# A change to a kernel

A Trainium2 kernel in raw Bass. Each change is traced through the code before it is run; then its result is given, and at the end why.

## The inputs

From the reference program:

~~~python
D_MODEL = 1024
BATCH = 1
SEQ = 512
DEPTH = 1
N_MIXERS = 2
N_HYENA_LAYERS = (DEPTH + N_MIXERS - 1) // N_MIXERS
N_NA_LAYERS = DEPTH // N_MIXERS
GRID_W = 64
RMS_EPS = 1e-6
HY_SHORT_CONV = 3
HY_EMB_DIM = 33
HY_N_BANDS = (HY_EMB_DIM - 1) // 2
HY_FILTER_WIDTH = 64
HY_FAST_DECAY_PCT = 0.3
HY_SLOW_DECAY_PCT = 1.5
HY_DECAY_TARGET = 1e-2
NA_HEADS = 16
NA_HEAD_DIM = D_MODEL // NA_HEADS
NA_KH = 8
NA_KW = 16
FFN_HIDDEN = -(-8 * D_MODEL // (3 * 256)) * 256
DEPTH_2 = 2
CHUNK = 64
N_MEM = 256
A_GROUPS = 4
A_GROUP_DIM = 128
A_WIDTH = A_GROUPS * A_GROUP_DIM
A_BLOCK = 128
FOX_HEADS = 8
FOX_HEAD_DIM = 64
FOX_WIDTH = FOX_HEADS * FOX_HEAD_DIM
Q_BLOCK = 128
POOL_WINDOWS = (2, 4, 8, 16)
POOL_GROUP_DIM = 128
POOL_WIDTH = len(POOL_WINDOWS) * POOL_GROUP_DIM
CONV_WIDTH = 512
CONV_K = 3
MIX_WIDTH = 1024
EVEN_IN = 2 * A_WIDTH + 3 * FOX_WIDTH + FOX_HEADS
ODD_IN = POOL_WIDTH + 3 * CONV_WIDTH
XA_HEADS = 4
XA_HEAD_DIM = 128
XA_WIDTH = XA_HEADS * XA_HEAD_DIM
def setup_inputs(seed=0):
    out = dict(first_inputs(seed))
    for name, value in second_inputs(seed + 1).items():
        if name != "x":
            out[name + "_2"] = value
    return out
def setup_inputs(seed=0):
    import zlib
    import numpy as np
    out = dict(_drawn_inputs(seed))
    spreads = {}
    factors = {'norm_ffn': 2.74,
     'hy_f_b1': 8.0,
     'hy_f_b2': 8.0,
     'hy_f_b3': 8.0,
     'hy_f_freq': 8.0,
     'g_xa_2': 8.0,
     'g_mem_2': 5.503,
     'xa_gq_2': 8.0,
     'xa_gk_2': 8.0,
     'e_g_qn_2': 6.017,
     'e_g_kn_2': 5.236,
     'o_s_pool_2': 2.932}
    for name, (base, spread) in spreads.items():
        noise = np.random.default_rng([zlib.crc32(name.encode()), seed]).standard_normal(out[name].shape)
        drawn = base * np.exp(spread * noise) if base else spread * noise
        out[name] = __import__('jax').numpy.asarray(drawn.astype(out[name].dtype))
    for name, factor in factors.items():
        out[name] = (out[name] * factor).astype(out[name].dtype)
    return out
~~~

## The kernel

This version passes the check below. Parts that the changes do not touch are left out, as marked.

~~~python
import math
from contextlib import ExitStack, contextmanager
import numpy as np
import concourse.bass as bass
from concourse import mybir
P = 128
T = 512
D = 1024
KT = D // P
TT = T // P
FF = -(-(8 * D) // (3 * 256)) * 256
FT = FF // P
# ... lines 13 to 19 left out
XH, XD = 4, 128
# ... lines 21 to 40 left out
COL, NCOL = param_columns()
# ... lines 42 to 87 left out
    order = [("S", 0, j) for j in range(tiles)]
# ... lines 89 to 95 left out
TAPS_AFTER = {2: (0, 0), 3: (0, 1), 4: (0, 2), 5: (0, 3), 7: (1, 0), 8: (1, 1), 9: (1, 2), 10: (1, 3)}
# ... lines 97 to 108 left out
class Count:
    def __init__(self, sem, step=1):
        self.sem, self.step, self.n, self.i, self.per = sem, step, 0, None, 0
    def value(self, back=0):
        v = self.step * (self.n - back)
        return v if self.i is None else self.i * (self.step * self.per) + v
    def next(self, k=1):
        self.n += k
        return self.value()
@contextmanager
def counted_loop(eng, trips, counts):
    start = {c: c.n for c in counts}
    with eng.Fori(0, trips) as i:
        for c, per in counts.items():
            c.i, c.per = i, per
        yield i
    for c, per in counts.items():
        assert c.n - start[c] == per, (c.sem, c.n - start[c], per)
        c.i, c.n = None, c.n + per * (trips - 1)
def build(nc, ins, out):
# ... lines 129 to 141 left out
        return nc.alloc_sbuf_tensor_at(name, list(shape), dtype, offset=offset)
# ... lines 143 to 145 left out
    param = at("param", [P, NCOL])
    ca = at("const_a_sb", [P, NCA])
    small = at("small", [P, 136])
# ... lines 149 to 156 left out
    a_hi = at("a_hi", [P, KT, T], F32R)
    a_lo = at("a_lo", [P, KT, T], F32R)
    tmp = [at(f"tmp{i}", [P, T]) for i in range(5)]
    rstd = at("rstd", [P, T])
    sumsq_at = base[0]
    sumsq = at("sumsq", [P, T])
    sq_at = base[0]
    sq = at("sq", [P, T])
# ... lines 165 to 169 left out
    def par(name, k=0, rows=P):
        return param[0:rows, COL[name] + k:COL[name] + k + 1]
# ... lines 172 to 248 left out
    late, _ = area(u_at)
# ... lines 250 to 283 left out
    acc = ctx.enter_context(nc.psum_tensor("acc", [P, 4, 512], F32))
    aux = ctx.enter_context(nc.psum_tensor("aux", [P, 4, 512], F32))
    def sem(name):
        return ctx.enter_context(nc.semaphore(name))
# ... lines 288 to 293 left out
    acc_free = sem("acc_free")
# ... lines 295 to 297 left out
    act_result = sem("act_result")
# ... lines 299 to 306 left out
    pe_input = sem("pe_input")
# ... lines 308 to 315 left out
    in_mem = [sem(f"in_mem{n}") for n in range(2)]
    exp_ready = sem("exp_ready")
    DOWN = [(0, 8), (8, 15), (15, 22)]
    assert DOWN[-1][1] == FT
    n_blocks = [0]
    block_outs = []
    mark, acc_mark = {}, {}
    def small_inputs(eng):
        r = 8
        for name, n in PARAM_A[1:] + PARAM_B:
            a = ins[name]
            if len(a.shape) > 1:
                a = a.rearrange({2: "a b -> (a b)", 3: "a b c -> (a b c)"}[len(a.shape)])
            dst, r0 = (row_a, r) if r < P else (row_b, r - P)
# ... lines 330 to 340 left out
    def half_inputs(eng, half):
        ch = slice(half * HALF, (half + 1) * HALF)
# ... lines 343 to 349 left out
    def _(pe):
        lo_seen, acc_freed, aux_freed = Count(w_lo_ready), Count(acc_free), Count(aux_free)
        inputs, squares = Count(pe_input), Count(sq_ready)
        n_acc, n_aux, scores = [0], [0], [0]
        def block_done(outs):
            block_outs.append(outs + scores[0] if outs else 0)
            if outs:
                scores[0] = 0
        def open_acc(name=None):
            acc_mark[name] = n_acc[0]
            if n_acc[0] >= 4:
                pe.wait_ge(acc_free, acc_freed.next())
            n_acc[0] += 1
            return acc[:, (n_acc[0] - 1) % 4, :]
        def open_aux(name=None):
            if n_aux[0] >= 4:
                pe.wait_ge(aux_free, aux_freed.next())
# ... lines 367 to 371 left out
        def operand(k=1):
            pe.wait_ge(pe_input, inputs.next(k))
        def second_half():
            pe.wait_ge(w_lo_ready, lo_seen.next())
        def block_in(k, width, whole=False):
            pe.wait_ge(w_lo_ready, lo_seen.next(2 if whole else 1))
            s = len(block_outs) % 2
            return [w[s][:, 0:k * width].rearrange("p (k c) -> p k c", k=k) for w in (w_hi, w_lo)]
        def exact(o, l_hi, l_lo, r_hi, r_lo, start, stop):
            nc.tensor.matmul(o, l_hi, r_hi, start=start, stop=False)
            nc.tensor.matmul(o, l_hi, r_lo, start=False, stop=False)
# ... lines 383 to 395 stand in the diff
                    last = exact(bank[0:rows, 0:n], wh[:, k, cs], wl[:, k, cs], r_hi[:, k, 0:n], r_lo[:, k, 0:n],
                                 k == 0, k == kt - 1)
                last.then_inc(acc_ready, 1)
                if between and o == 0:
                    between()
            block_done(outs)
        def token_blocks(l_hi, l_lo, tiles, name=None, between=None):
            banks = []
            for b in range(2):
                wh, wl = block_in(4, 512)
                for t in range(tiles):
                    if b == 0:
                        banks.append(open_acc((name, t)))
                    for k in range(4):
                        if t == 0 and k == 2:
                            second_half()
                        ts = slice(t * P, (t + 1) * P)
# ... lines 413 to 416 left out
                if b == 0:
                    last.then_inc(w_passed, 1)
                block_done(tiles if b else 0)
                if between and b == 0:
# ... lines 421 to 427 stand in the diff
            bank = open_aux("stats_columns")
            for j, s in enumerate(sums):
                for t in range(TT):
                    last = nc.tensor.matmul(bank[:, TT * j + t:TT * j + t + 1], s[:, t * P:(t + 1) * P], ones[:, 0:1],
# ... lines 432 to 439 left out
        def plain(name, l, r, rows=P, n=T):
            bank = open_aux(name)
            nc.tensor.matmul(bank[0:rows, 0:n], l, r, start=True, stop=True).then_inc(aux_ready, 1)
        def out_projection(r_hi, r_lo, ready=0, after_first=None):
            for j in range(4):
                wide_block(r_hi, r_lo, wait_from=ready if j == 0 else KT)
# ... lines 446 to 452 left out
        def layer(j):
            if j:
                pe.wait_ge(sine_ready, j)
            plain(("layer", j), (fw1, fw2, fw3)[j][:, :], (hbuf if j else feat)[:, :], rows=64)
# ... lines 457 to 474 left out
        def x_stats():
            aux_result(("x", KT - 1))
            stats(wait=False)
        for b in range(12):
            between = {0: x_stats, 1: lambda: layer(1), 2: lambda: layer(2)}.get(b)
            if b - 1 in TAPS_AFTER:
                between = lambda b=b: taps(*TAPS_AFTER[b - 1])
            wide_block(a_hi, a_lo, between=between, wait_from=0 if b == 0 else KT)
# ... lines 483 to 515 left out
        def inverse(half):
            wh, wl = block_in(4, T, whole=True)
            banks = [open_acc() for _ in range(4)]
            for j in range(2):
                operand()
                for ct in range(4):
                    cs = slice(ct * P, (ct + 1) * P)
                    for odd in range(2):
                        ns = slice(256 * odd, 256 * (odd + 1))
# ... lines 525 to 532 left out
                elif j == 0:
                    pe.wait_ge(in_x_again, 16)
                    for k in range(KT):
                        transposes(("x again", k), [x_again[:, t, k * P:(k + 1) * P] for t in range(TT)])
            block_done(4)
        signal(0)
        forward(0)
        inverse(0)
        forward(1)
        operand(4)
# ... lines 543 to 549 stand in the diff
                    wide_block(a_hi, a_lo)
            block_outs.extend([2, 2] * (FT // 2 - 2))
            n_acc[0] += 4 * (FT // 2 - 2)
            h_in = [0]
            for pair in range(4):
                banks = []
                for k0, k1 in DOWN:
                    wh, wl = block_in(k1 - k0, 256)
                    for o in range(2):
                        if k0 == 0:
                            banks.append(open_acc())
                        cs = slice(o * P, (o + 1) * P)
                        for k in range(k0, k1):
                            if h_in[0] == k:
                                operand()
                                h_in[0] += 1
                            if o == 0 and k - k0 == 4:
                                second_half()
                            last = exact(banks[o], wh[:, k - k0, cs], wl[:, k - k0, cs], h_hi[:, k, :], h_lo[:, k, :],
                                         k == 0, k == FT - 1)
                        if k1 == FT:
                            last.then_inc(acc_ready, 1)
                    if k1 != FT:
                        last.then_inc(w_passed, 1)
                    block_done(2 if k1 == FT else 0)
        swiglu()
        def even_stats():
            stats()
            stats(tmp[4], wait=False)
            stats_columns(sumsq, tmp[4])
        def gmlp(g):
            bank = open_aux(("gmlp", g))
            for t in range(TT):
# ... lines 583 to 589 stand in the diff
        token_blocks(a_hi, a_lo, TT)
        for _ in range(2):
            wide_block(a_hi, a_lo)
        operand(2)
        for g in range(4):
            gmlp(g)
        for _ in range(2):
            wide_block(a_hi, a_lo)
        bank = open_aux("qk_stats")
        for i in range(8):
            pe.wait_ge(sq_ready, squares.next())
# ... lines 601 to 603 left out
        wide_block(a_hi, a_lo, outs=1, rows=8)
        token_blocks(a_hi, a_lo, TT)
        operand(5)
        for i in (0, 4, 1, 5, 2, 6, 3, 7):
            plain(("head_scale", i), cb_e[0:16, P * i:P * (i + 1)], tmp[4][0:16, :])
        for what, h, qt in FOX_ORDER:
            i, rows = h // 2, slice(64 * (h % 2), 64 * (h % 2) + 64)
            if what == "S":
# ... lines 612 to 616 left out
                nc.tensor.matmul(bank[:, 0:n], q_t[rows, i, qt * P:n], k_t[rows, i, 0:n], start=True, stop=False)
# ... lines 618 to 621 left out
            elif what == "T":
                acc_result(("S", h, qt))
                transposes(("T", h, qt), [prob_e[qt][:, kt * P:(kt + 1) * P] for kt in range(qt + 1)])
            else:
                aux_result(("T", h, TT - 1))
                bank = open_aux(("O", h))
                for kt in range(TT):
                    last = nc.tensor.matmul(bank[:, kt * P:T], v_tok[:, kt, i * P:(i + 1) * P], pt_e[:, kt, kt * P:T],
                                            start=kt == 0, stop=kt == TT - 1)
                last.then_inc(aux_ready, 1)
# ... lines 632 to 638 stand in the diff
            def query_columns():
                bank = open_aux("query_columns")
                for h in range(XH):
                    pe.wait_ge(sq_ready, squares.next())
# ... lines 643 to 645 left out
                for t in range(TT):
                    last = nc.tensor.matmul(bank[:, 16 + t:17 + t], sumsq[:, t * P:(t + 1) * P], ones[:, 0:1],
# ... lines 648 to 651 left out
            wide_block(a_hi, a_lo, wait_from=0, name=("query", layer, 0))
            key_transposes()
            wide_block(a_hi, a_lo, name=("query", layer, 1))
            token_blocks(m_hi, m_lo, 2, name=("value", layer), between=query_columns)
            for what, h, j in CROSS_ORDER:
                if what == "S":
# ... lines 658 to 662 left out
                    for e in range(2):
                        qs = slice((2 * j + e) * P, (2 * j + e + 1) * P)
# ... lines 665 to 671 left out
                else:
                    aux_result(("cross", layer, "T", h, 1))
                    if h == 0:
                        acc_result((("value", layer), 1))
                    hs = slice(h * P, (h + 1) * P)
# ... lines 677 to 679 left out
                                     m == 0, m == 1)
                    last.then_inc(aux_ready, 1)
            aux_result(("cross", layer, "O", XH - 1, 0))
            for _ in range(2):
# ... lines 684 to 690 stand in the diff
                operand()
                plain(("pool", g), w_pool[:, g, :], pooled[g][:, :])
        pe.wait_ge(in_pool, 16)
        for j in range(2):
            wide_block(a_hi, a_lo)
            wide_block(a_hi, a_lo)
            if j == 0:
                pool_products(range(4))
            wide_block(a_hi, a_lo)
        out_projection(yo_hi, yo_lo, ready=4, after_first=lambda: memory_transposes(1))
        cross(1)
        swiglu()
        for k in range(KT):
            pe.wait_ge(acc_free, n_acc[0] - KT + 1 + k)
            transposes(("out", k), [x[:, k, t * P:(t + 1) * P] for t in range(TT)])
    @block.vector
    def _(dve):
        V = nc.vector
        acc_done, acc_read = Count(acc_ready), Count(acc_free)
        aux_done, aux_read = Count(aux_ready), Count(aux_free)
        to_act, from_act, to_pe, steps = Count(act_input), Count(act_result), Count(pe_input), Count(dve_step)
        n_acc, n_aux = [0], [0]
# ... lines 713 to 715 left out
        def settle():
            if newest[0].n:
                dve.wait_ge(newest[0].sem, newest[0].value())
        def signal_with(ins, counter):
            ins.then_inc(counter.sem, 1)
            counter.next()
            newest[0] = counter
        def step(ins):
            signal_with(ins, steps)
            settle()
        def for_act(ins):
            signal_with(ins, to_act)
        def for_pe(ins):
            signal_with(ins, to_pe)
        def acted(k=1):
            dve.wait_ge(act_result, from_act.next(k))
        def take_acc():
            settle()
            dve.wait_ge(acc_ready, acc_done.next())
            n_acc[0] += 1
            return acc[:, (n_acc[0] - 1) % 4, :]
        def free_acc(ins, again=False):
            signal_with(ins, acc_read)
            if again:
                settle()
        def take_aux():
            settle()
            dve.wait_ge(aux_ready, aux_done.next())
            n_aux[0] += 1
            return aux[:, (n_aux[0] - 1) % 4, :]
        def free_aux(ins, again=False):
            signal_with(ins, aux_read)
            if again:
                settle()
        def inverse_root(dst, src, n, scratch, psum, eps):
            half, t = scratch
            first = V.tensor_scalar(half, src, 0.5 / n, 0.5 * eps, ALU.mult, ALU.add)
            if psum:
                free_aux(first, again=True)
            else:
                step(first)
            step(V.tensor_scalar(dst.bitcast(I32), half.bitcast(I32), -0.5, float(0x5F3759DF - (1 << 22) - (1 << 31)),
                                 ALU.mult, ALU.add))
            for n_step in range(3):
                step(V.tensor_tensor(t, dst, dst, ALU.mult))
                step(V.tensor_tensor(t, t, half, ALU.mult))
                yield V.scalar_tensor_tensor(dst, t, 1.5, dst, ALU.subtract, ALU.mult)
        def root(dst, src, n, scratch, psum=True, last=step, eps=EPS):
            for j, ins in enumerate(inverse_root(dst, src, n, scratch, psum, eps)):
                (last if j == 2 else step)(ins)
        NEWTON = (tmp[2][:, :], tmp[3][:, :])
        def stats():
# ... lines 768 to 779 stand in the diff
                last(V.tensor_copy(sums[:, :], square[:, :]))
# ... lines 781 to 792 stand in the diff
            bank, gain = take_aux(), par("norm_mix", k)
            acted()
            for_pe(V.scalar_tensor_tensor(a_lo[:, k, :], bank, gain, a_hi[:, k, :].bitcast(F32), ALU.mult, ALU.subtract))
            add_square(k, sumsq, tmp[k % 2], last=free_aux)
        free_aux(V.tensor_copy(param[:, :], take_aux()[:, 0:NCOL]), again=True)
        step(V.tensor_copy(alt_r[:, :], c("alt", P)))
        def layer_argument(j):
            bank = take_aux()
            free_aux(V.tensor_scalar(hbuf[:, :], bank[0:64, :], par("hy_f_b%d" % (j + 1), rows=64),
                                     par("hy_f_freq", rows=64), ALU.add, ALU.mult), again=True)
            magic = 1.5 * 2.0 ** 23
            step(V.tensor_scalar(kbuf[:, :], hbuf[:, :], 1.0 / (2 * math.pi), magic, ALU.mult, ALU.add))
            step(V.tensor_scalar(kbuf[:, :], kbuf[:, :], -magic, None, ALU.add))
            for part in TWO_PI:
                step(V.scalar_tensor_tensor(hbuf[:, :], kbuf[:, :], -part, hbuf[:, :], ALU.mult, ALU.add))
            for_act(V.tensor_scalar(hbuf[:, :], hbuf[:, :], PI_BELOW, -PI_BELOW, ALU.min, ALU.max))
        layer_argument(0)
        def convolved(part, ct, e):
            z, t = zbuf[e], tmp[e]
            acted()
            row = part * KT + ct
            step(V.scalar_tensor_tensor(t[:, :], z[:, 1:T + 1], par("hy_conv_w", 24 + row), t[:, :],
                                        ALU.mult, ALU.add))
            dst = (x0[:, ct, :], s_t[:, ct, :], t[:, :])[part]
            step(V.scalar_tensor_tensor(dst, z[:, 2:T + 2], par("hy_conv_w", 48 + row), t[:, :],
                                        ALU.mult, ALU.add))
            if part == 2:
                last = for_act if ct == KT - 1 else step
                last(V.tensor_tensor(s_t[:, ct, :], t[:, :], s_t[:, ct, :], ALU.mult))
        def taps(half, n):
            acted()
            if (half, n) != (0, 0):
                dve.wait_ge(tap_sum, taps_summed.next())
# ... lines 826 to 853 left out
        def forward(half):
            for f in range(4):
# ... lines 856 to 896 left out
                for_act(last)
                if f == 3:
                    spectrum_low_halves(1)
        def spectrum_low_halves(j):
            acted()
            for t in (j, 2 + j, 4 + j, 6 + j):
                ins = V.tensor_tensor(y_lo[:, t, :], y_raw[:, t, :], y_hi[:, t, :].bitcast(F32), ALU.subtract)
            for_pe(ins)
        def inverse(half):
            for ct in range(4):
                k = 4 * half + ct
                t = tmp[ct % 2][:, :]
                free_acc(V.tensor_scalar(t.rearrange("p (n two) -> p two n", two=2),
                                         take_acc().rearrange("p (two n) -> p two n", two=2),
                                         small[:, 32 + k:33 + k], None, ALU.mult), again=True)
                step(V.scalar_tensor_tensor(t, s_t[:, k, :], par("hy_skip", k), t, ALU.mult, ALU.add))
                for_act(V.tensor_tensor(t, t, x0[:, k, :], ALU.mult))
                acted()
# ... lines 915 to 917 left out
        for half in range(2):
            free_aux(V.reciprocal(small[:, 32 + 4 * half:36 + 4 * half], take_aux()[:, 0:4]), again=True)
        signal(1)
        inverse(0)
        forward(1)
# ... lines 923 to 932 stand in the diff
            for j in range(2):
                acted()
                free_acc(V.tensor_tensor(tmp[2 + j][:, :], take_acc(), rstd[:, :], ALU.mult), again=True)
                for_act(V.tensor_tensor(tmp[2 + j][:, :], tmp[2 + j][:, :], tmp[j][:, :], ALU.mult))
            for j in range(2):
                acted()
                halve(h_hi[:, first + j, :], h_lo[:, first + j, :], tmp[2 + j][:, :])
        def swiglu(finish):
            stats()
            hidden_pair(0)
            with counted_loop(dve, FT // 2 - 1, {acc_done: 4, acc_read: 4, to_act: 2, from_act: 4, to_pe: 2}) as i:
# ... lines 944 to 959 stand in the diff
        s1, s12 = tmp[0][:, :], tmp[1][:, :]
        free_aux(V.tensor_copy(s1, take_aux()), again=True)
        free_aux(V.scalar_tensor_tensor(s12, s1, EPS, take_aux(), ALU.mult, ALU.add), again=True)
        root(rstd[:, :], s12, D, NEWTON, psum=False, eps=EPS * EPS)
        free_aux(V.tensor_copy(small[:, 44:52], take_aux()[:, 0:8]), again=True)
        step(V.tensor_copy(rms1[:, :], s1))
        for i in range(4):
            free_acc(V.tensor_tensor(tmp[i % 2][:, :], take_acc(), rstd[:, :], ALU.mult))
            acted()
        free_aux(V.tensor_copy(w_sp[:, :, :].rearrange("p g t -> p (g t)"), take_aux()), again=True)
        for_pe(V.memset(w_sp[CH:P, :, 0:CH], 0.0))
        root(rms1[:, :], rms1[:, :], D, NEWTON, psum=False)
        for k in range(KT):
            step(V.scalar_tensor_tensor(x[:, k, :], x[:, k, :], par("norm_final", k), rms1[:, :], ALU.mult, ALU.mult))
        step(V.scalar_tensor_tensor(small[:, 48:52], small[:, 44:48], EPS, small[:, 48:52], ALU.mult, ALU.add))
        root(rcol, small[:, 48:52], D, (small[:, 52:56], small[:, 56:60]), psum=False, eps=EPS * EPS)
        for t in range(TT):
            free_acc(V.tensor_scalar(tmp[t % 2][:, :], take_acc(), rcol[:, t:t + 1], None, ALU.mult))
            acted()
            step(V.tensor_reduce(small[:, 56 + 4 * t:60 + 4 * t], tmp[2][:, :].rearrange("p (g c) -> p g c", g=4),
                                 axis=AX.X, op=ALU.add))
# ... lines 981 to 986 left out
        for_pe(ins)
        for i in range(4):
            free_acc(V.tensor_tensor(q_t[:, i, :], take_acc(), rstd[:, :], ALU.mult))
# ... lines 990 to 1026 left out
        for what, h, qt in FOX_ORDER:
# ... lines 1028 to 1038 left out
            else:
# ... lines 1040 to 1042 left out
                rows = slice(64 * (h % 2), 64 * (h % 2) + 64)
# ... lines 1044 to 1047 left out
        def memory(layer):
            acted()
            step(V.tensor_scalar(small[:, 28:30], small[:, 22:24], EPS / D, EPS * EPS, ALU.mult, ALU.add))
            root(small[:, 20:22], small[:, 22:24], D, (small[:, 24:26], small[:, 26:28]), psum=False)
            for j in range(4):
                bank = take_aux()
                acted()
                for e in range(2):
                    k = 2 * j + e
                    ins = V.scalar_tensor_tensor(m_lo[:, k, :], bank[:, e * M:(e + 1) * M], par("g_mem_2", 8 * layer + k),
                                                 m_hi[:, k, :].bitcast(F32), ALU.mult, ALU.subtract)
                free_aux(ins)
# ... lines 1060 to 1062 left out
        def cross(layer):
# ... lines 1064 to 1074 left out
            for m in range(2):
                scale = small[:, 32 + 4 * m:36 + 4 * m].rearrange("p (h one) -> p h one", one=1).to_broadcast([P, XH, P])
# ... lines 1077 to 1103 left out
            def normalize_pending():
                while pending:
                    h, j = pending.pop()
                    i = (2 * h + j) % 4
                    dve.wait_ge(exp_ready, exps.next())
# ... lines 1109 to 1188 left out
        swiglu(last_residual)
        for k in range(KT):
            free_aux(V.tensor_copy(o_tok[:, :, k * P:(k + 1) * P], take_aux().rearrange("p (t c) -> p t c", t=TT)))
    @block.scalar
    def _(act):
        S = nc.scalar
        evac, results, steps, inputs = Count(acc_free), Count(act_result), Count(act_step), Count(act_input)
# ... lines 1196 to 1198 left out
        def split_next():
            b = n_split[0]
            if b >= len(block_outs):
                return
            act.wait_ge(raw_ready[b % 2], raw[b % 2].next())
            if b >= 2:
                outs = block_outs[b - 2]
                if outs:
                    act.wait_ge(acc_ready, outs_done.next(outs))
                else:
                    act.wait_ge(w_passed, passed.next())
            for half in BLK_HALVES:
                S.activation(w_hi[b % 2][:, half], w_raw[b % 2][:, half], ACT.Copy).then_inc(w_hi_ready, 1)
            n_split[0] += 1
        def result(ins):
            ins.then_inc(act_result, 1)
        def step(ins):
            ins.then_inc(act_step, 1)
            act.wait_ge(act_step, steps.next())
        def given(k=1):
# ... lines 1219 to 1233 stand in the diff
        act.dma_start(row_a[0:8, :], ins["norm_mix"].rearrange("a (r c) -> (a r) c", c=P)).then_inc(in_gain, 16)
        def sine(j):
            given()
            S.activation(h3[:, :] if j == 2 else hbuf[:, :], hbuf[:, :], ACT.Sin).then_inc(sine_ready, 1)
        for k in range(KT):
            if k == 3:
                split_next()
# ... lines 1241 to 1244 left out
            S.activation(tmp[k % 2][:, :], aux[:, n % 4, :], ACT.Square)
            if k == 0:
                act.wait_ge(aux_free, n)
            result(S.activation(a_hi[:, k, :], aux[:, n % 4, :], ACT.Copy, scale=par("norm_mix", k)))
        split_next()
        sine(0)
        def windows(half, n):
# ... lines 1252 to 1254 left out
            for r in range(2):
                ins_ = S.activation(window[r][:, :], decay[:, r, :], ACT.Exp, scale=c("negt", 1, n))
            result(ins_)
        def even_odd_hi(n):
            S.activation(e_hi[:, n, :], eo[:, 0, n, :], ACT.Copy)
            S.activation(o_hi[:, n, :], eo[:, 1, n, :], ACT.Copy).then_inc(eo_hi_ready, 1)
        def tap_halves(half, n):
            given()
# ... lines 1263 to 1268 left out
        for b in range(12):
            j, part = b // 3, b % 3
            for e in range(2):
# ... lines 1272 to 1277 left out
                result(S.activation(t[:, :], z[:, 0:T], ACT.Identity, bias=par("hy_conv_b", row),
                                    scale=par("hy_conv_w", row)))
# ... lines 1280 to 1285 left out
        def signal(half):
            for t in range(TT):
                act.wait_ge(aux_ready, mark[("s", half, t)] + 1)
                n = mark[("s", half, t)]
                result(S.activation(s_hi[:, t, :], aux[:, n % 4, :], ACT.Copy))
        def forward(half):
            for j in range(2):
                evac.next(4)
                if (half, j) == (1, 1):
                    evacuated()
                    act.dma_start(x_again[:, :, :], ins["x"][0].rearrange("(t p) d -> p t d", p=P)).then_inc(in_x_again, 16)
                    evac.next(3)
                else:
                    evac.next(4)
                split_next()
# ... lines 1301 to 1303 left out
                given()
                for t in (j, 2 + j, 4 + j, 6 + j):
                    ins_ = S.activation(y_hi[:, t, :], y_raw[:, t, :], ACT.Copy)
                result(ins_)
        def inverse(half):
            for ct in range(4):
                if ct == 3:
                    split_next()
                evac.next()
                given()
                result(S.activation(c_hi[:, 4 * half + ct, :], tmp[ct % 2][:, :], ACT.Copy))
        given()
        act.wait_ge(tap_sum, 2 * TT)
        signal(0)
        forward(0)
        signal(1)
# ... lines 1320 to 1326 stand in the diff
                    split_next()
                evacuated()
                result(S.activation(tmp[j][:, :], tmp[j][:, :], ACT.Silu))
            for j in range(2):
                if j:
                    split_next()
                evac.next()
                given()
                result(S.activation(h_hi[:, first + j, :], tmp[2 + j][:, :], ACT.Copy))
        def swiglu(each):
            hidden_pair(0)
            before = n_split[0]
            with counted_loop(act, FT // 2 - 1, {raw[0]: 1, raw[1]: 1, outs_done: 4, evac: 4, inputs: 2}) as i:
                hidden_pair(2 * i + 2)
            n_split[0] = before + 2 * (FT // 2 - 1)
            for pair in range(4):
# ... lines 1343 to 1356 stand in the diff
                          ins["e_b_s_2"].rearrange("a g t -> a (g t)").to_broadcast([P, T])),
                         (cb_e[:, :], ins["const_b"][:, 0:1024]),
                         (small[0:8, 0:1], ins["e_b_f_2"].rearrange("a h -> h a"))):
            act.dma_start(dst, src).then_inc(in_even, 16)
        for i in range(4):
            if i % 2:
                split_next()
            evacuated()
            result(S.activation(u_t[:, i, :], tmp[i % 2][:, :], ACT.Gelu_apprx_tanh))
        split_next()
        for t in range(TT):
            if t == TT - 1:
                split_next()
            evacuated()
            step(S.activation(g_tok[:, t, :], tmp[t % 2][:, :], ACT.Gelu_apprx_tanh))
            result(S.activation(tmp[2][:, :], g_tok[:, t, :], ACT.Square))
        def squares(dst, src):
            for i in range(4):
                if i % 2:
                    split_next()
                evacuated()
                S.activation(dst[:, i, :], src[:, i, :], ACT.Square).then_inc(sq_ready, 1)
        squares(sq_q, q_t)
        for g in range(4):
            given()
            result(S.activation(ye_hi[:, g, :], tmp[1][:, :], ACT.Copy))
        squares(sq_k, k_t)
        split_next()
        evac.next()
        given()
        step(S.activation(tmp[1][0:8, :], tmp[0][0:8, :], ACT.Abs))
        step(S.activation(tmp[2][0:8, :], tmp[1][0:8, :], ACT.Exp, scale=-1.0))
        result(S.activation(tmp[2][0:8, :], tmp[2][0:8, :], ACT.Ln, bias=1.0))
        given()
        for j in range(2):
            act.dma_start(tmp[2 + j][0:8, :], ins["const_b"][0:8, 1024 + j * T:1024 + (j + 1) * T]).then_inc(in_sel, 16)
        for _ in range(2):
            split_next()
        evac.next(4)
        for what, h, qt in FOX_ORDER:
            if what == "S":
                given()
                evac.next()
                result(S.activation(prob_e[qt][:, :], acc[:, acc_mark[("S", h, qt)] % 4, 0:P * (qt + 1)], ACT.Exp,
# ... lines 1401 to 1403 left out
        def memory(layer):
            act.wait_ge(in_mem[layer], 16)
            for m in range(2):
                ins_ = S.activation(xq_hi[:, 2 * m:2 * m + 2, :].rearrange("p a b -> p (a b)"), mem[:, m, :], ACT.Square,
                                    accum_out=small[:, 22 + m:23 + m])
            result(ins_)
            for j in range(4):
                n = mark[("mem", layer, j)]
                act.wait_ge(aux_ready, n + 1)
                for e in range(2):
                    k = 2 * j + e
                    ins_ = S.activation(m_hi[:, k, :], aux[:, n % 4, e * M:(e + 1) * M], ACT.Copy,
# ... lines 1416 to 1422 stand in the diff
                act.wait_ge(acc_ready, n + 1)
                return acc[:, n % 4, :]
            def aux_bank(name):
                n = mark[name]
                act.wait_ge(aux_ready, n + 1)
                return aux[:, n % 4, :]
            def query(i):
                bank = acc_bank((("query", layer, i // 2), i % 2))
                S.activation(sq_xq[:, i, :], bank, ACT.Square).then_inc(sq_ready, 1)
                result(S.activation(xq_hi[:, i, :], bank, ACT.Copy))
            split_next()
            for m in range(2):
                result(S.activation(tmp[m][:, :], acc_bank((("key", layer), m)), ACT.Square))
            split_next()
            query(0)
            query(1)
            split_next()
            for m in range(2):
                bank = aux_bank(("key", layer, m))
                result(S.activation(xk_hi[:, :, m * P:(m + 1) * P], bank.rearrange("p (h c) -> p h c", h=XH), ACT.Copy,
                                    scale=small[:, 1:2]))
            query(2)
            query(3)
            split_next()
            split_next()
            for m in range(2):
                result(S.activation(xv_hi[:, m, :], acc_bank((("value", layer), m)), ACT.Copy, scale=small[:, 20 + m:21 + m]))
            split_next()
            evac.next(8)
            for what, h, j in CROSS_ORDER:
                if what == "S":
                    given()
                    evac.next()
                    i = (2 * h + j) % 4
                    bank = acc_bank(("cross", layer, h, j))
                    for e in range(2):
                        c = 4 * h + 2 * j + e
                        ins_ = S.activation(xp[i][:, e, :], bank[:, e * M:(e + 1) * M], ACT.Exp,
                                            scale=small[:, 96 + c:97 + c], bias=small[:, 88 + 2 * i + e:89 + 2 * i + e],
                                            accum_out=small[:, 8 + 2 * i + e:9 + 2 * i + e])
                    ins_.then_inc(exp_ready, 1)
                elif what == "T":
                    bank = aux_bank(("cross", layer, what, h, j))
# ... lines 1466 to 1474 stand in the diff
        evac.next(4)
        for j in range(2):
            split_next()
            split_next()
            evac.next(4)
            if j == 0:
                for g in range(4):
                    n = mark[("pool", g)]
                    act.wait_ge(aux_ready, n + 1)
                    result(S.activation(yo_hi[:, g, :], aux[:, n % 4, :], ACT.Copy, scale=par("o_s_pool_2", g)))
            for e in range(2):
                if e:
                    split_next()
                evac.next()
# ... lines 1489 to 1497 stand in the diff
            nc.gpsimd.memset(w_raw[s][:, :], 0.0).then_inc(raw_clear, 1)
        hi_seen = Count(w_hi_ready)
        def lo_half(s):
            for half in BLK_HALVES:
                pool.wait_ge(w_hi_ready, hi_seen.next())
                nc.gpsimd.tensor_tensor(w_lo[s][:, half], w_raw[s][:, half], w_hi[s][:, half].bitcast(F32), ALU.subtract)\
                    .then_inc(w_lo_ready, 1)
        def add_taps(sums, first):
            pool.wait_ge(tap_abs, abs_seen.next())
            if first:
                nc.gpsimd.tensor_tensor(sums[:, :], tap[0][:, :], tap[1][:, :], ALU.add).then_inc(tap_sum, 1)
            else:
                nc.gpsimd.tensor_tensor(sums[:, :], sums[:, :], tap[0][:, :], ALU.add).then_inc(pool_step, 1)
                pool.wait_ge(pool_step, steps.next())
                nc.gpsimd.tensor_tensor(sums[:, :], sums[:, :], tap[1][:, :], ALU.add).then_inc(tap_sum, 1)
        def even_odd_lo(n):
            pool.wait_ge(eo_hi_ready, eo_seen.next())
            for hi, lo, j in ((e_hi, e_lo, 0), (o_hi, o_lo, 1)):
                nc.gpsimd.tensor_tensor(lo[:, n, :], eo[:, j, n, :], hi[:, n, :].bitcast(F32), ALU.subtract)\
# ... lines 1517 to 1520 left out
        for b in range(12):
            if b - 1 in TAPS_AFTER:
                half, n = TAPS_AFTER[b - 1]
                add_taps((sumsq, sq)[half], n == 0)
# ... lines 1525 to 1538 left out
    def _(sp):
        lo_seen = Count(w_lo_ready)
        def load(src, k):
            s = n_blocks[0] % 2
            if n_blocks[0] >= 2:
                sp.wait_ge(w_lo_ready, lo_seen.next(2))
# ... lines 1545 to 1549 left out
        def rows(w):
# ... lines 1551 to 1556 left out
        def swiglu(gate, up, down):
            for j, w in enumerate((gate, up)):
                wide(w, 0)
            n = n_blocks[0]
            with counted_loop(sp, FT // 2 - 1, {lo_seen: 4}) as i:
                for w in (gate, up):
                    load(rows(w)[:, :, bass.ds(i * 256 + 256, 256)], KT)
            n_blocks[0] = n + 2 * (FT // 2 - 1)
            for pair in range(4):
                for k0, k1 in DOWN:
                    wide(down, 256 * pair, k0=k0, k1=k1)
# ... lines 1568 to 1620 left out
        sp.wait_ge(out_done, 16 * KT)
    ctx.close()
def kernel(**inputs):
# ... lines 1624 to 1628 left out
    arrays, ins = {}, {}
    given = {n: _np.ascontiguousarray(a) for n, a in inputs.items() if not n.startswith("na_")}
    for name, a in {**given, **shape_constants()}.items():
        arrays[f"in_{name}"] = a
        ins[name] = nc.dram_tensor(f"in_{name}", a.shape, _mybir.dt.from_np(a.dtype), kind="ExternalInput").ap()
# ... lines 1634 to 1637 left out
~~~

## The check

Each version is built for the chip and then run in the instruction-level simulator with its race detector on. The run must end, and the outputs must be finite and agree with the reference within bounds. A version can fail by a data race, a semaphore race, a deadlock, NaN or inf, wrong values, a read of memory that it has not written, or a refusal by the build. The simulator fills memory that was never written with NaN and refuses most reads of bytes that still belong to an earlier tile. The race detector takes semaphore waits and drains, with what follows from them, as order. Queue order serves between TensorE's matmuls and transposes, except in the row-tile case below; on another engine it does not order a compute instruction's write after an earlier compute instruction's read, whatever the distance. It also counts as data races, when nothing orders them, two engines on one PSUM bank and 32-partition quadrant, reads included; two matmuls from different row tiles of one tiling mode into one bank and quadrant; and two Pool instructions in which different Q7 cores both read or both write the same 16 partitions, the cores being counted from each operand's start partition. A wait on an engine's compute instruction covers its earlier compute instructions. Most reads of SBUF or PSUM bytes last written under another tensor's name are refused, padding included.

## Change 1, to the kernel above

~~~diff
--- before.py
+++ after.py
@@ -383,13 +383,16 @@
             return nc.tensor.matmul(o, l_lo, r_hi, start=False, stop=stop)
         def acc_result(name):
             pe.wait_ge(acc_free, acc_mark[name] + 1)
-        def wide_block(r_hi, r_lo, kt=KT, outs=2, between=None, wait_from=KT, n=T, rows=P, name=None):
+        def wide_block(r_hi, r_lo, kt=KT, outs=2, between=None, wait_from=KT, n=T, rows=P, name=None,
+                       inside=None):
             wh, wl = block_in(kt, rows * outs, whole=kt * rows * outs <= HALF_BLK)
             for o in range(outs):
                 bank = open_acc((name, o))
                 for k in range(kt):
                     if k >= wait_from and o == 0:
                         operand()
+                    if inside and o == 1 and k == kt // 2:
+                        inside()
                     if o == 0 and k * rows * outs == HALF_BLK:
                         second_half()
                     cs = slice(o * rows, (o + 1) * rows)
@@ -421,7 +424,7 @@
                     between()
         def stats(sums=sumsq, wait=True):
             if wait:
-                operand()
+                pe.wait_ge(acc_free, n_acc[0] - 2)
             bank = open_aux("stats")
             nc.tensor.matmul(bank, ones[:, :], sums[:, :], start=True, stop=True).then_inc(aux_ready, 1)
         def stats_columns(*sums):
@@ -543,7 +546,7 @@
         inverse(1)
         out_projection(c_hi, c_lo, ready=4)
         def swiglu():
-            wide_block(a_hi, a_lo, between=stats, wait_from=0)
+            wide_block(a_hi, a_lo, inside=stats, wait_from=0)
             wide_block(a_hi, a_lo)
             with counted_loop(pe, FT // 2 - 1, {lo_seen: 4, acc_freed: 4}):
                 for _ in range(2):
@@ -583,7 +586,7 @@
                 last = nc.tensor.matmul(bank[:, t * P:(t + 1) * P], g_tok[:, t, g * P:(g + 1) * P], w_sp[:, g, :],
                                         start=True, stop=True)
             last.then_inc(aux_ready, 1)
-        wide_block(a_hi, a_lo, between=even_stats, wait_from=0)
+        wide_block(a_hi, a_lo, inside=even_stats, wait_from=0)
         wide_block(a_hi, a_lo)
         pe.wait_ge(in_even, 16 * 5)
         transposes("w_sp", [w_sp[:, g, :] for g in range(4)])
@@ -632,7 +635,6 @@
         out_projection(ye_hi, ye_lo, ready=4, after_first=lambda: memory_transposes(0))
         def cross(layer):
             def key_transposes():
-                operand()
                 for m in range(2):
                     acc_result((("key", layer), m))
                     transposes(("key", layer, m), [k_tok[:, m, h * P:(h + 1) * P] for h in range(XH)])
@@ -684,7 +686,7 @@
                 wide_block(xo_hi, xo_lo, kt=4, outs=4)
         cross(0)
         swiglu()
-        wide_block(a_hi, a_lo, between=stats, wait_from=0)
+        wide_block(a_hi, a_lo, inside=stats, wait_from=0)
         wide_block(a_hi, a_lo)
         def pool_products(gs):
             for g in gs:
@@ -768,12 +770,17 @@
             root(rstd[:, :], take_aux(), D, NEWTON)
         def halve(hi, lo, src, last=for_pe):
             last(V.tensor_tensor(lo, src, hi.bitcast(F32), ALU.subtract))
-        def operand(k, gain):
-            step(V.tensor_scalar(a_hi[:, k, :], x[:, k, :], gain, None, ALU.mult))
+        def operand_low(k, gain):
+            acted()
             for_pe(V.scalar_tensor_tensor(a_lo[:, k, :], x[:, k, :], gain, a_hi[:, k, :].bitcast(F32),
                                           ALU.mult, ALU.subtract))
+        def squares_of(k, bank):
             acted()
-            add_square(k, sumsq, sq)
+            if k == 0:
+                ins = V.tensor_copy(sumsq[:, :], bank)
+            else:
+                ins = V.tensor_tensor(sumsq[:, :], sumsq[:, :], bank, ALU.add)
+            free_acc(ins, again=True)
         def add_square(k, sums, square, last=None):
             last = last or (for_pe if k == KT - 1 else step)
             if k == 0:
@@ -781,12 +788,22 @@
             else:
                 last(V.tensor_tensor(sums[:, :], sums[:, :], square[:, :], ALU.add))
         def residual(next_gain, after_second=None):
+            add = lambda k, bank: V.tensor_tensor(x[:, k, :], x[:, k, :], bank, ALU.add)
+            normed_sum(add, next_gain, after_second)
+        def normed_sum(add, next_gain, after_second=None):
+            late = []
             for k in range(KT):
                 bank = take_acc()
-                free_acc(V.tensor_tensor(x[:, k, :], x[:, k, :], bank, ALU.add), again=True)
-                operand(k, par(*next_gain(k)))
+                for_act(add(k, bank))
+                settle()
+                if late:
+                    squares_of(*late.pop())
+                operand_low(k, par(*next_gain(k)))
+                late.append((k, bank))
                 if k == 1 and after_second:
+                    squares_of(*late.pop())
                     after_second()
+            squares_of(*late.pop())
         step(V.memset(ones[:, :], 1.0))
         free_aux(V.tensor_copy(param[:, 0:8], take_aux()[:, 0:8]), again=True)
         for k in range(KT):
@@ -923,10 +940,8 @@
         for k in range(KT):
             free_aux(V.tensor_copy(x[:, k, :], take_aux()))
         inverse(1)
-        for k in range(KT):
-            bank = take_acc()
-            free_acc(V.scalar_tensor_tensor(x[:, k, :], bank, par("hy_b_out", k), x[:, k, :], ALU.add, ALU.add), again=True)
-            operand(k, par("norm_ffn", k))
+        normed_sum(lambda k, bank: V.scalar_tensor_tensor(x[:, k, :], bank, par("hy_b_out", k), x[:, k, :], ALU.add, ALU.add),
+                   lambda k: ("norm_ffn", k))
         def hidden_pair(first):
             for j in range(2):
                 free_acc(V.tensor_tensor(tmp[j][:, :], take_acc(), rstd[:, :], ALU.mult))
@@ -944,16 +959,22 @@
                 hidden_pair(2 * i + 2)
             finish()
         def final_residual():
+            gains = slice(COL["norm_final"], COL["norm_final"] + KT), slice(COL["g_mix_2"], COL["g_mix_2"] + KT)
+            step(V.tensor_tensor(small[:, 80:80 + KT], param[:, gains[0]], param[:, gains[1]], ALU.mult))
+            late = []
             for k in range(KT):
-                free_acc(V.tensor_tensor(x[:, k, :], x[:, k, :], take_acc(), ALU.add), again=True)
-                step(V.tensor_tensor(small[:, 80 + k:81 + k], par("norm_final", k), par("g_mix_2", k), ALU.mult))
-                gain = small[:, 80 + k:81 + k]
-                step(V.tensor_scalar(a_hi[:, k, :], x[:, k, :], gain, None, ALU.mult))
-                for_pe(V.scalar_tensor_tensor(a_lo[:, k, :], x[:, k, :], gain, a_hi[:, k, :].bitcast(F32),
-                                              ALU.mult, ALU.subtract))
-                acted()
-                add_square(k, tmp[4], tmp[3], last=step)
-                add_square(k, sumsq, sq)
+                bank = take_acc()
+                for_act(V.tensor_tensor(x[:, k, :], x[:, k, :], bank, ALU.add))
+                settle()
+                if late:
+                    squares_of(*late.pop())
+                    add_square(k - 1, tmp[4], tmp[(k - 1) % 2], last=step)
+                operand_low(k, small[:, 80 + k:81 + k])
+                late.append((k, bank))
+            k, bank = late.pop()
+            acted()
+            add_square(k, tmp[4], tmp[k % 2], last=step)
+            free_acc(V.tensor_tensor(sumsq[:, :], sumsq[:, :], bank, ALU.add), again=True)
         swiglu(final_residual)
         rcol = small[:, 40:44]
         rms1 = tmp[4]
@@ -1219,15 +1240,20 @@
             act.wait_ge(act_input, inputs.next(k))
         def evacuated(k=1):
             act.wait_ge(acc_free, evac.next(k))
-        def square(k):
-            result(S.activation(sq[:, :], x[:, k, :], ACT.Square))
-        def residual(blocks=4, per=2, after_second=None):
+        def new_x(k, gain, also=None):
+            bank = acc[:, evac.n % 4, :]
+            evac.next()
+            given()
+            result(S.activation(a_hi[:, k, :], x[:, k, :], ACT.Copy, scale=gain))
+            if also:
+                also(k)
+            result(S.activation(bank, x[:, k, :], ACT.Square))
+        def residual(gain, blocks=4, per=2, after_second=None):
             for b in range(blocks):
                 for k in range(per * b, per * (b + 1)):
+                    new_x(k, par(*gain(k)))
                     if k == per * (b + 1) - 1:
                         split_next()
-                    evacuated()
-                    square(k)
                     if k == 1 and after_second:
                         after_second()
         act.dma_start(ca[:, 0:P], ins["const_a"][:, 0:P]).then_inc(in_ident, 16)
@@ -1320,7 +1346,7 @@
         inverse(0)
         forward(1)
         inverse(1)
-        residual()
+        residual(lambda k: ("norm_ffn", k))
         def hidden_pair(first):
             for j in range(2):
                 if j:
@@ -1343,14 +1369,11 @@
                 split_next()
                 split_next()
                 for k in (2 * pair, 2 * pair + 1):
-                    if k % 2:
-                        split_next()
-                    evacuated()
                     each(k)
+                split_next()
         def final_square(k):
-            S.activation(tmp[3][:, :], x[:, k, :], ACT.Square, scale=par("norm_final", k))
-            square(k)
-        swiglu(final_square)
+            S.activation(tmp[k % 2][:, :], x[:, k, :], ACT.Square, scale=par("norm_final", k))
+        swiglu(lambda k: new_x(k, small[:, 80 + k:81 + k], also=final_square))
         for dst, src in ((w_sp[:, :, :], ins["e_w_s_2"][0].rearrange("g t s -> t g s")),
                          (gv_bc[:, :], ins["e_g_v_2"].to_broadcast([P, T])),
                          (bs_bc[:, :, :].rearrange("p g t -> p (g t)"),
@@ -1416,7 +1439,7 @@
                                         scale=par("g_mem_2", 8 * layer + k))
                 result(ins_)
         load_memory(0)
-        residual(after_second=lambda: memory(0))
+        residual(lambda k: ("g_xa_2", k), after_second=lambda: memory(0))
         def cross(layer):
             def acc_bank(name):
                 n = acc_mark[name]
@@ -1466,9 +1489,9 @@
                     result(S.activation(xpt_hi[h % 2][:, :, j * M:(j + 1) * M], bank.rearrange("p (m q) -> p m q", m=2), ACT.Copy))
                 else:
                     result(S.activation(xo_hi[:, h, :], aux_bank(("cross", layer, what, h, 0)), ACT.Copy))
-            residual(blocks=2, per=4)
+            residual(lambda k: ("g_ffn_2", 8 * layer + k), blocks=2, per=4)
         cross(0)
-        swiglu(square)
+        swiglu(lambda k: new_x(k, par("g_mix_2", 8 + k)))
         act.dma_start(w_pool[:, :, :], ins["o_w_pool_2"][0].rearrange("g c d -> c g d")).then_inc(in_pool, 16)
         split_next()
         split_next()
@@ -1489,9 +1512,9 @@
                 given()
                 result(S.activation(yo_hi[:, 4 + 2 * j + e, :], tmp[2 + e][:, :], ACT.Copy))
         load_memory(1)
-        residual(after_second=lambda: memory(1))
+        residual(lambda k: ("g_xa_2", 8 + k), after_second=lambda: memory(1))
         cross(1)
-        swiglu(lambda k: None)
+        swiglu(lambda k: evacuated())
     @block.gpsimd
     def _(pool):
         for s in range(2):
~~~

### Trace

1. Hunks in order.
   - PE `wide_block` gains `inside`, called at `o == 1`, `k == kt // 2`.
   - `stats` waits on `acc_free` at `n_acc[0] - 2` instead of taking `pe_input`.
   - Three callers move from `between` to `inside`. `key_transposes` drops `operand()`.
   - DVE gets `operand_low`, `squares_of` and `normed_sum`, using `a_lo`, `sumsq` and the acc banks. The hyena sum uses `normed_sum`.
   - `final_residual` fills `small[:, 80:88]` at once and uses `tmp[0]`, `tmp[1]`, `tmp[4]`.
   - ACT gets `new_x`, which writes `a_hi` and squares into `acc[:, evac.n % 4, :]`. Residual and swiglu callers pass gains, and some `split_next` calls move.

2. Does `pe_input` balance? The old residual gave 8 operand signals plus one from `add_square` at k=7, 9 in all. PE took 8 with `wait_from=0` and one in `stats` or `key_transposes`. The new side gives 8 and takes 8. `final_residual` also goes from 9 to 8. Balanced for all three swiglu entries, the even stage, the odd stage and cross.

3. Do `act_input` and `act_result` balance? Each k has one `for_act(add...)` and one `given()`. ACT gives a_hi(k), then square(k). DVE takes in the order a_hi0, sq0, a_hi1, sq1, up to a_hi7, sq7: at k=1 `squares_of(0)` runs, then `operand_low(1)`, and the last pop takes sq7. With `after_second`, sq1 is taken before `memory`, and ACT runs `memory` after `new_x(1)`. In `final_residual`, sq(k-1) comes before a_hi(k), and the last `acted()` takes sq7. The orders agree. The `last_residual` pass has only `evacuated()` on ACT and adds no result.

4. Is the ACT bank the right one? `evac.n` before `next()` is the acc index of this k if all evacuations are counted.
   - Swiglu loop trips add 4 and leave the remainder unchanged.
   - Even stage: PE opens 4, 4, 4, 4, 1, 4, then the S banks. ACT counts 4 (`u_t`), 4 (`g_tok`), 4, 4, 1, 4, then one per S.
   - Cross: key 2, query 4, value 2 against `evac.next(8)`, then one per S on each side.
   - Odd stage: PE 2+2+6+6 = 16; ACT 4 + 2·(4+2) = 16.
   - Hyena forward: ACT counts 8 per j; PE's forward lines are left out, as is part of the b loop. The printed absolute waits depend on the same count.
   The bank follows `take_acc` wherever it can be counted.

5. Can two engines meet in that bank? PE's last matmul increments `acc_ready`, DVE waits, then `add` reads the bank and signals ACT. `given()` follows, ACT writes Square, and `result` signals. `squares_of` waits and reads, then `free_acc` releases the bank. PE reopens four banks later after that release. Meanwhile DVE's `add(k+1)` is in the next bank. The Trainium skill's PSUM page counts collisions per bank and quadrant, so different banks are harmless. ACT's write is fp32, and each DVE instruction takes one PSUM tensor input.

6. Does the later release starve PE? Free(k) now needs ready(k+1), except k=1 with memory, and k=7.
   - Out projection: block 2 opens banks for k=4 and 5, needing free(0) and free(1), thus ready(2) from block 1, already issued. To open its banks the next block needs free(4) and free(5), thus ready(6) at most.
   - Cross projection, four outputs per block: opening k=7 needs free(3), which needs ready(4). That comes from o=0 of the same block, before o=3 opens.
   - Down projection: pair 2 needs ready(2) from pair 1.
   No cycle appears.

7. Can the moved splits hang? With two blocks split ahead, a residual split for P2 waits on P0's two outputs, and `new_x(1)` needs only those. W0 is split after `new_x(5)` and W1 after `new_x(7)`. PE may stop in W0 at `inside` for free(7), but that depends on P3, ACT's square 7 and DVE, none of which needs W1. In swiglu, the first split makes d2 after d0, the second the next d0 after d1, and the third the next d1 after d2. `new_x` needs d2's outputs, and d2 was split first. The last pair follows the same order.

8. Does `stats` see finished sums? At `inside`, `n_acc[0]` includes both banks of the block, so `n_acc[0] - 2` is every earlier bank, k=7 included. Its release is on the instruction that writes `sumsq`. For `even_stats`, the tmp[4] addition is a settled `step` before that release. For cross, `acc_result((("key", layer), m))` asks for a release later than all eight residual releases, so `query_columns` finds `sumsq` complete. Whether `k_tok` is complete at that same release depends on left-out DVE lines. The removed wait had its signal from the residual's ninth increment by the count in step 2, so it was not a separate guard for `k_tok`.

9. Can `a_hi` be overwritten under PE's reads? ACT's copy follows `given()`, DVE's add follows `acc_ready` of a later matmul, and a wait covers PE's earlier instructions. `a_lo` has the same chain. PE's `operand()` waits for `operand_low(k)`, which itself waited for ACT's `a_hi[k]`, so both halves are covered.

10. Does tmp reuse in the final pass race? ACT writes `tmp[k % 2]` after add(k). DVE read the same buffer in `add_square(k-2)` during iteration k-1, settled before add(k). At k=0, the last hidden-pair readers of `tmp[0]` precede DVE's signal; k=1 likewise. The write of tmp is before the bank-square result that DVE awaits. `x[:, k, :]` is read by both activations after the add, and its next rewrite follows the awaited square.

11. Are the gains ready? `small[:, 80:88]` is eight products from eight adjacent columns of each gain, written by a settled step before add(0); ACT reads column 80+k after `given()`. Other printed uses of `small` stay below 80 or from 88 on. The remaining gains are `norm_ffn`, and `g_xa_2`, `g_ffn_2`, `g_mix_2` with offset 8 for layer 1. Some matching DVE calls are left out. `ACT.Copy` with a [P,1] scale into `a_hi` is already used at the start.

12. Numerically `sumsq` still gets copy at k=0 and additions for 1 to 7, in the same order. `stats` and its consumers keep the same aux order, as `inside` still precedes the next block's aux work.

13. The riskiest access is ACT's square into a live acc bank. `given()` before it and `acted()` before `free_acc` close it. The remaining risk lies in left-out lines: key handling and the bank count in hyena. The forecast is a pass.

Verdict before the run: it passes the check (chance of passing: 86 in 100).

### Result

The version passed the check. It also gave the right result on a Trainium2 chip.

## Why change 1 passed

A near version failed with a data race:

~~~text
PsumBankConflict: PSUM bank conflict (core 0): DVE READ(acc) and the earlier Activation READ(acc) both use PSUM bank 0, partitions 0-31, and nothing orders them: the earlier instruction is Activation instruction #197 and engine DVE is only synchronized with Activation instructions through #196.
Prior Instruction I-10810 : ACT Activation out=[dt.float32@x_54_set:[[4096, 128], [1, 512]]] in=[dt.float32@acc_set:[[2048, 128], [1, 512]], 0, 1, 0] func=ActivationFunctionType.Copy 
[cut]
~~~

From that version to this one (the hunks that bear on the fault; 3 others are left out):

~~~diff
--- before.py
+++ after.py
@@ -773,8 +771,8 @@
         def halve(hi, lo, src, last=for_pe):
             last(V.tensor_tensor(lo, src, hi.bitcast(F32), ALU.subtract))
-        def operand_low(k, bank, gain):
+        def operand_low(k, gain):
             acted()
-            for_pe(V.scalar_tensor_tensor(a_lo[:, k, :], bank, gain, a_hi[:, k, :].bitcast(F32), ALU.mult, ALU.subtract))
-            low_done.append(to_pe.value())
+            for_pe(V.scalar_tensor_tensor(a_lo[:, k, :], x[:, k, :], gain, a_hi[:, k, :].bitcast(F32),
+                                          ALU.mult, ALU.subtract))
         def squares_of(k, bank):
             acted()
@@ -791,5 +789,5 @@
                 last(V.tensor_tensor(sums[:, :], sums[:, :], square[:, :], ALU.add))
         def residual(next_gain, after_second=None):
-            add = lambda k, bank: V.tensor_tensor(bank, x[:, k, :], bank, ALU.add)
+            add = lambda k, bank: V.tensor_tensor(x[:, k, :], x[:, k, :], bank, ALU.add)
             normed_sum(add, next_gain, after_second)
         def normed_sum(add, next_gain, after_second=None):
@@ -801,5 +799,5 @@
                 if late:
                     squares_of(*late.pop())
-                operand_low(k, bank, par(*next_gain(k)))
+                operand_low(k, par(*next_gain(k)))
                 late.append((k, bank))
                 if k == 1 and after_second:
@@ -943,5 +941,5 @@
             free_aux(V.tensor_copy(x[:, k, :], take_aux()))
         inverse(1)
-        normed_sum(lambda k, bank: V.scalar_tensor_tensor(bank, bank, par("hy_b_out", k), x[:, k, :], ALU.add, ALU.add),
+        normed_sum(lambda k, bank: V.scalar_tensor_tensor(x[:, k, :], bank, par("hy_b_out", k), x[:, k, :], ALU.add, ALU.add),
                    lambda k: ("norm_ffn", k))
         def hidden_pair(first):
@@ -967,10 +965,10 @@
             for k in range(KT):
                 bank = take_acc()
-                for_act(V.tensor_tensor(bank, x[:, k, :], bank, ALU.add))
+                for_act(V.tensor_tensor(x[:, k, :], x[:, k, :], bank, ALU.add))
                 settle()
                 if late:
                     squares_of(*late.pop())
                     add_square(k - 1, tmp[4], tmp[(k - 1) % 2], last=step)
-                operand_low(k, bank, small[:, 80 + k:81 + k])
+                operand_low(k, small[:, 80 + k:81 + k])
                 late.append((k, bank))
             k, bank = late.pop()
@@ -1247,11 +1245,8 @@
             evac.next()
             given()
-            result(S.activation(a_hi[:, k, :], bank, ACT.Copy, scale=gain))
-            S.activation(x[:, k, :], bank, ACT.Copy)
+            result(S.activation(a_hi[:, k, :], x[:, k, :], ACT.Copy, scale=gain))
             if also:
-                also(k, bank)
-            act.wait_ge(pe_input, low_done[lows.pop()])
-            result(S.activation(bank, bank, ACT.Square))
-        lows = list(reversed(range(len(low_done))))
+                also(k)
+            result(S.activation(bank, x[:, k, :], ACT.Square))
         def residual(gain, blocks=4, per=2, after_second=None):
             for b in range(blocks):
~~~

The easiest break is one PSUM bank used by DVE and ACT at once. `operand_low` calls `acted()`, which covers only ACT's copy into `a_hi`. ACT may then already be running its next instruction, the `Square` into `bank`.

That overlap is harmless because `operand_low` reads `x[:, k, :]` and `a_hi`, both in SBUF. ACT's copy also reads `x`. The bank has three users in sequence:
- DVE's add reads it, and `for_act` with `given()` closes that.
- ACT's `Square` writes it.
- `squares_of` reads it after its own `acted()`, and `free_acc` then releases it to PE.

The near version kept the sum in the bank. ACT's `S.activation(x[:, k, :], bank, ACT.Copy)` came after the `result` that DVE awaited and carried no increment, while `operand_low` read the same `bank`. The message fits: the prior instruction is an ACT Copy from `acc` into `x_54`, #197, with DVE synchronized only through #196. The message's line for the DVE reader is cut, but in the printed code the DVE instruction that reads `bank` right after that `acted()` is the one in `operand_low`.

The deciding rule, two engines on one bank and quadrant with reads included, stands in the check and the message. The Trainium skill's PSUM page reports the same collision, read against read too, on trn2.

The trace in hindsight. The forecast was right. Step 5 decided it, with the `given()` and `acted()` waits around ACT's write of the bank. It did not spell out that `operand_low(k)` may run beside that `Square` and is safe only because its inputs are in SBUF.

The recount agrees: 9 old `pe_input` signals against 8 new, 16 odd-stage banks on PE and on ACT, and 8 key, query and value banks in cross.

Steps 4, 8 and 11 leaned on left-out lines: the hyena bank count, the `k_tok` release, and the matching DVE gains. The simulator pass and the right result on the chip settle these doubts for this version.

To carry over. When ACT and DVE take turns on a PSUM bank, check which instruction carries each increment, and whether anything ACT issues after it touches the bank while the released DVE instruction reads that bank.
